# A change to a kernel

A Trainium2 kernel in Tile for eight cores. Each change is traced through the code before it is run; then its result is given, and at the end why.

## The inputs

From the reference program:

~~~python
D_MODEL = 1024
BATCH = 1
SEQ = 256
DEPTH = 2
MIX_WIDTH = D_MODEL
DN_HEAD_DIM = 128
DN_WIDTH = D_MODEL // 2
DN_HEADS = DN_WIDTH // DN_HEAD_DIM
SB_HEAD_DIM = 64
SB_WIDTH = MIX_WIDTH - DN_WIDTH
SB_HEADS = SB_WIDTH // SB_HEAD_DIM
CONV_K = 4
CHUNK = 64
SB_BLOCK = 128
D_FF = 2816
N_EXPERTS = 8
TOP_K = 2
D_FF_EXPERT = 3584
N_DENSE = (DEPTH + 1) // 2
N_MOE = DEPTH // 2
EPS = 1e-6
IN_SPLITS = (DN_WIDTH, DN_WIDTH, DN_WIDTH, DN_WIDTH, DN_HEADS, DN_HEADS, SB_WIDTH, SB_WIDTH, SB_WIDTH)
P_IN = sum(IN_SPLITS)
kernel_name = "hybrid_deltanet_stickbreaking_moe"
_drawn_inputs = setup_float32
def setup_float32(seed: int = 0) -> dict:
    key = jax.random.key(0)
    ks = jax.random.split(key, 19)
    def normal(k, shape, scale):
        return jax.random.normal(k, shape, jnp.float32) * scale
    def gain(k, shape):
        return 1.0 + 0.05 * jax.random.normal(k, shape, jnp.float32)
    x = normal(ks[0], (BATCH, SEQ, D_MODEL), 1.0)
    norm_mix_pre = gain(ks[1], (DEPTH, D_MODEL))
    norm_mix_post = gain(ks[2], (DEPTH, D_MODEL))
    norm_ffn_pre = gain(ks[3], (DEPTH, D_MODEL))
    norm_ffn_post = gain(ks[4], (DEPTH, D_MODEL))
    w_in = normal(ks[5], (DEPTH, D_MODEL, P_IN), D_MODEL ** -0.5)
    conv_w = normal(ks[6], (DEPTH, CONV_K, 3 * DN_WIDTH), CONV_K ** -0.5)
    dn_a_log = jnp.log(jax.random.uniform(ks[7], (DEPTH, DN_HEADS), jnp.float32, 1.0, 16.0))
    dt = jnp.exp(jax.random.uniform(ks[8], (DEPTH, DN_HEADS), jnp.float32, math.log(1e-3), math.log(1e-1)))
    dn_dt_bias = dt + jnp.log(-jnp.expm1(-dt))
    dn_norm_w = gain(ks[9], (DEPTH, DN_HEAD_DIM))
    sb_norm_w = gain(ks[10], (DEPTH, SB_HEAD_DIM))
    w_out = normal(ks[11], (DEPTH, MIX_WIDTH, D_MODEL), MIX_WIDTH ** -0.5)
    ffn_w_gate = normal(ks[12], (N_DENSE, D_MODEL, D_FF), D_MODEL ** -0.5)
    ffn_w_up = normal(ks[13], (N_DENSE, D_MODEL, D_FF), D_MODEL ** -0.5)
    ffn_w_down = normal(ks[14], (N_DENSE, D_FF, D_MODEL), D_FF ** -0.5)
    router_w = normal(ks[15], (N_MOE, D_MODEL, N_EXPERTS), D_MODEL ** -0.5)
    moe_w_gate = normal(ks[16], (N_MOE, N_EXPERTS, D_MODEL, D_FF_EXPERT), D_MODEL ** -0.5)
    moe_w_up = normal(ks[17], (N_MOE, N_EXPERTS, D_MODEL, D_FF_EXPERT), D_MODEL ** -0.5)
    moe_w_down = normal(ks[18], (N_MOE, N_EXPERTS, D_FF_EXPERT, D_MODEL), D_FF_EXPERT ** -0.5)
    return {"x": x, "norm_mix_pre": norm_mix_pre, "norm_mix_post": norm_mix_post,
            "norm_ffn_pre": norm_ffn_pre, "norm_ffn_post": norm_ffn_post, "w_in": w_in,
            "conv_w": conv_w, "dn_a_log": dn_a_log, "dn_dt_bias": dn_dt_bias, "dn_norm_w": dn_norm_w,
            "sb_norm_w": sb_norm_w, "w_out": w_out, "ffn_w_gate": ffn_w_gate, "ffn_w_up": ffn_w_up,
            "ffn_w_down": ffn_w_down, "router_w": router_w, "moe_w_gate": moe_w_gate,
            "moe_w_up": moe_w_up, "moe_w_down": moe_w_down}
def setup_float32(seed=0):
    import zlib
    import numpy as np
    out = dict(_drawn_inputs(seed))
    spreads = {}
    factors = {}
    for name, (base, spread) in spreads.items():
        noise = np.random.default_rng([zlib.crc32(name.encode()), seed]).standard_normal(out[name].shape)
        drawn = base * np.exp(spread * noise) if base else spread * noise
        out[name] = __import__('jax').numpy.asarray(drawn.astype(out[name].dtype))
    for name, factor in factors.items():
        out[name] = (out[name] * factor).astype(out[name].dtype)
    return out
def setup_inputs():
    return {k: jnp.asarray(v).astype(jnp.bfloat16) for k, v in setup_float32(0).items()}
~~~

## The kernel

This version passes the check below. Parts that the changes do not touch are left out, as marked.

~~~python
import math
from concourse import mybir
import concourse.bass as bass
from concourse.kernels.custom_comms.mesh import tile_mesh_einops_device
A = mybir.AluOpType
F = mybir.ActivationFunctionType
BF = mybir.dt.bfloat16
HF = mybir.dt.float16
FP = mybir.dt.float32
I32 = mybir.dt.int32
SYNC = mybir.DependencyInfo(mybir.DependencyClass.Sync, mybir.DependencyReason.DATA)
MESH = ("core_a", "core_b", "hbm")
GROUPS = [list(range(8))]
T = 256
D = 1024
NEG = -30000.0
EPS = 1e-6
FF = 3584
HSCALE = 1.0 / 16.0
def input_shard_spec():
    return {
        "ffn_w_gate": (None, None, MESH),
        "ffn_w_up": (None, None, MESH),
        "ffn_w_down": (None, MESH, None),
        "moe_w_gate": (None, MESH, None, None),
        "moe_w_up": (None, MESH, None, None),
        "moe_w_down": (None, MESH, None, None),
    }
class Kernel:
    def __init__(self, tc, ins, outs):
        self.tc, self.nc, self.ins, self.out = tc, tc.nc, ins, outs[0]
        self.uid = 0
    def nm(self, base):
        self.uid += 1
        return f"{base}_{self.uid}"
    TAGS = {
# ... lines 37 to 40 left out
    def sb(self, tag, shape, dt, pool=None):
        return (pool or self.mix).tile(shape, dt, name=self.nm(tag), tag=self.TAGS.get(tag, tag) if pool is None else tag)
    def ps(self, shape=(128, 512), dt=FP):
        return self.psum.tile(list(shape), dt, name=self.nm("ps"), tag="ps")
    def mm(self, out, lhsT, rhs, start, stop):
        return self.nc.tensor.matmul(out, lhsT, rhs, start=start, stop=stop)
    def warm(self, n, rhs):
        k, cols = rhs.partition_size(), rhs.free_size()
        for _ in range(n):
            self.mm(self.scr[:, 0:cols], self.ident16[0:k], rhs, True, True)
    def act(self, out, in_, func, **kw):
        return self.nc.scalar.activation(out=out, in_=in_, func=func, **kw)
    def tt(self, out, a, b, op, eng=None):
        return (eng or self.nc.vector).tensor_tensor(out=out, in0=a, in1=b, op=op)
    def ts(self, out, a, s1, s2, op0, op1=None, eng=None):
        kw = dict(out=out, in0=a, scalar1=s1, scalar2=s2, op0=op0)
        if op1 is not None:
            kw["op1"] = op1
        return (eng or self.nc.vector).tensor_scalar(**kw)
    def stt(self, out, a, s, b, op0, op1):
        return self.nc.vector.scalar_tensor_tensor(out=out, in0=a, scalar=s, in1=b, op0=op0, op1=op1)
    def cp(self, out, in_, eng=None):
        return (eng or self.nc.vector).tensor_copy(out=out, in_=in_)
    def a2a(self, out, in_):
        tile_mesh_einops_device(self.tc, out, in_, rearrange="R p S f -> S p R f", replica_groups=GROUPS)
    def ag(self, out, in_):
        tile_mesh_einops_device(self.tc, out, in_, repeat="R p f -> S p R f", replica_groups=GROUPS)
    def queue_moe(self):
        wg, wu, wd = (self.ins[k][0, 0] for k in ("moe_w_gate", "moe_w_up", "moe_w_down"))
        q = []
        half = FF // 2
        for h in range(2):
            for k in range(8):
                for dst, src in ((self.mg, wg), (self.mu, wu)):
                    t = dst[k][h]
                    if t is not None:
                        q.append((lambda t=t: t[:], src[k * 128:(k + 1) * 128, h * half:(h + 1) * half]))
        self.pref = q
        self.md = []
    def put_up(self, ap):
        k = self.late_up.pop(0)
        self.mu[k][1] = ap
        self.pref.append((lambda: ap, self.ins["moe_w_up"][0, 0][k * 128:(k + 1) * 128, FF // 2:]))
    def put_down(self, ap):
        k = len(self.md)
        self.md.append(ap)
        self.pref.append((lambda: ap, self.ins["moe_w_down"][0, 0][k * 128:(k + 1) * 128, :]))
    def slots(self, tags, ups, downs):
        half = FF // 2
        ts = [self.big.tile([128, half * ups + 1024 * downs], BF, name=self.nm("slot"), tag=t) for t in tags]
        for t in ts:
            for i in range(ups):
                self.put_up(t[:, half * i:half * i + half])
        for t in ts:
            for i in range(downs):
                self.put_down(t[:, half * ups + 1024 * i:half * ups + 1024 * i + 1024])
    def queue_late(self, pool):
        for i in range(len(self.late_up)):
            self.put_up(pool.tile([128, FF // 2], BF, name=f"mul{i}")[:])
        for i in range(28 - len(self.md)):
            self.put_down(pool.tile([128, 1024], BF, name=f"md{i}")[:])
    def prefetch(self, n, anchor=None):
        for _ in range(min(n, len(self.pref))):
            dst, src = self.pref.pop(0)
            i = self.nc.sync.dma_start(out=dst(), in_=src)
            if anchor is not None:
                self.tc.add_manual_dep(i.ins, anchor.ins.name, SYNC, reason="prefetch pacing")
    def load_win(self, l, extra=lambda: None, late=0):
        nc, big = self.nc, self.big
        w = self.big.tile([128, 8, 578], BF, name=f"win{l}", tag="win")
        src = self.ins["w_in"][l].rearrange("(k p) n -> p k n", p=128)
        p = self.pid_s
        ba = self.sb("ba8", [128, 8, 8], BF, self.const)
        h = p // 2
        loads = [(128, h * 128 + 512, 128), extra, None, (512, p * 64 + 3080, 64), (0, h * 128, 128), (256, p * 64 + 1024, 64),
                 (320, p * 64 + 1536, 64), (384, p * 64 + 2056, 64), (448, p * 64 + 2568, 64)]
        def column(col, off, n):
            return nc.sync.dma_start(out=w[:, :, col:col + n], in_=src[:, :, bass.ds(off, n)])
        for v in loads[:len(loads) - late]:
            if callable(v):
                v()
            elif v is None:
                nc.sync.dma_start(out=ba[:], in_=src[:, :, 2048:2056])
            else:
                column(*v)
        def rest(anchor):
            for v in loads[len(loads) - late:]:
                self.tc.add_manual_dep(column(*v).ins, anchor.ins.name, SYNC, reason="prefetch pacing")
        self.win_rest = rest
        hg = self.pid_g // 2
        nc.gpsimd.tensor_copy(out=w[:, :, 576:577], in_=ba[:, :, bass.ds(hg, 1)])
        nc.gpsimd.tensor_copy(out=w[:, :, 577:578], in_=ba[:, :, bass.ds(hg + 4, 1)])
        return w
    def load_wout(self, l, anchor=None):
        w = self.big.tile([128, 8, 1024], BF, name=f"wout{l}", tag="wout")
        src = self.ins["w_out"][l]
        for o in (0, 64):
            d = self.nc.sync.dma_start(out=w[o:o + 64], in_=src[8 * o:8 * o + 512, :].rearrange("(r p) n -> p r n", p=64))
            if anchor is not None:
                self.tc.add_manual_dep(d.ins, anchor.ins.name, SYNC, reason="prefetch pacing")
        return w
    def constants(self):
        nc, c = self.nc, self.const
        g = nc.gpsimd
        def t(name, n, dt):
            keep = name in ("ones", "eps", "identf", "ident", "ident16", "cf", "lnq")
            return (c if keep else self.mix).tile([128, n], dt, name=name, tag=name)
# ... lines 148 to 154 left out
        nc.vector.memset(zerof[:], 0.0)
        def sel(out, in_, cmp, fill, step=1, base=0, cm=-1, pat=None):
            g.affine_select(out=out, in_=in_, pattern=pat or [[step, 128]], compare_op=cmp, fill=fill, base=base,
                            channel_multiplier=cm)
        self.identf = t("identf", 128, FP)
        sel(self.identf[:], onef[:], A.is_equal, 0.0)
        self.ident = t("ident", 128, BF)
        g.tensor_copy(out=self.ident[:], in_=self.identf[:])
# ... lines 163 to 194 left out
    def constants2(self):
        mstr, b16 = self.late
        self.stt(self.mN16[:], mstr[:], -1.0, b16[:], A.mult, A.mult)
        self.stt(self.mNoff[:], mstr[:], -1.0, self.mN16[:], A.mult, A.subtract)
        self.ts(self.id16s[:], self.identf[:], 1.0 / HSCALE, None, A.mult)
    def params(self, prn):
        nc, ins = self.nc, self.ins
        self.prm = self.const.tile([128, 96], FP, name="prmT", tag="prmT")
        pt = self.ps((128, 1024), BF)
        nc.tensor.transpose(pt[:, 0:16], prn[:], self.ident[0:16, 0:16])
        self.cp(self.prm[:, 0:16], pt[:, 0:16])
    def params2(self):
        nc, ins = self.nc, self.ins
        prm = self.prm0
        s = nc.sync
        p, h = self.pid_s, self.pid_s // 2
        cw = ins["conv_w"].rearrange("l j n -> (l j) n")
        s.dma_start(out=prm[8:16, :], in_=cw[:, bass.ds(h * 128 + 512, 128)])
        s.dma_start(out=prm[0:8, :], in_=cw[:, bass.ds(h * 128, 128)])
        s.dma_start(out=prm[16:24, 0:64], in_=cw[:, bass.ds(p * 64 + 1024, 64)])
    def params3(self, prm):
        nc = self.nc
        pt = self.ps((128, 1024), BF)
        nc.tensor.transpose(pt[:, 0:32], prm[0:32, :], self.ident[0:32, 0:32])
        self.cp(self.prm[:, 64:88], pt[:, 0:24])
        self.ad = self.const.tile([128, 2, 2], FP, name="adc", tag="adc")
        hg = self.pid_g // 2
        for l in range(2):
            nc.gpsimd.tensor_copy(out=self.ad[:, :, l:l + 1], in_=self.ad8[:, :, bass.ds(hg + 4 * l, 1)])
        self.negA = self.const.tile([128, 2], FP, name="negA", tag="negA")
        self.act(self.negA[:], self.ad[:, 0, :], F.Exp)
        self.ts(self.negA[:], self.negA[:], -1.0, None, A.mult)
        self.diag = [self.make_diag(0, (None, nc.gpsimd, nc.gpsimd))]
    def params4(self):
        nc, ins = self.nc, self.ins
        prn = self.const.tile([64, 128], BF, name="prn2", tag="prn2")
        nc.gpsimd.memset(prn[:], 0.0)
        s, p = nc.sync, self.pid_s
        for i, k in enumerate(("norm_mix_post", "norm_ffn_pre", "norm_ffn_post")):
            s.dma_start(out=prn[16 * i:16 * i + 16, :], in_=ins[k].rearrange("l (c p) -> (l c) p", p=128))
        s.dma_start(out=prn[48:50, 0:64], in_=ins["dn_norm_w"][:, bass.ds((p % 2) * 64, 64)])
        s.dma_start(out=prn[48:50, 64:128], in_=ins["sb_norm_w"][:, :])
        s.dma_start(out=prn[50:52, 64:128], in_=ins["dn_norm_w"][:, bass.ds((p % 2) * 64, 64)])
        self.prn2 = prn
    def params5(self):
        prn, nc = self.prn2, self.nc
        pt = self.ps((128, 1024), BF)
        nc.tensor.transpose(pt[:, 0:64], prn[:], self.ident[0:64, 0:64])
        self.cp(self.prm[:, 16:64], pt[:, 0:48])
        self.cp(self.prm[:, 88:92], pt[:, 48:52])
    def make_diag(self, l, eng, anchor=None):
        dq = self.mix.tile([128, 4, 128], BF, name=f"dq{l}", tag="dq")
        dk = self.mix.tile([128, 4, 128], BF, name=f"dk{l}", tag="dk")
        dv = self.mix.tile([64, 4, 64], BF, name=f"dv{l}", tag="dv")
        r = 4 * l
        for (t, n, o), e in zip(((dk, 128, 72), (dq, 128, 64), (dv, 64, 80)), eng):
            for j in range(4):
                i = self.ts(t[:, j, :], self.ident[0:n, 0:n], self.prm[0:n, o + r + j:o + r + j + 1], None, A.mult, eng=e)
                if anchor is not None:
                    self.tc.add_manual_dep(i.ins, anchor.ins.name, SYNC, reason="after the exchange")
        return dq, dk, dv
    def rsqrt(self, out, in_, scale=1.0, post=None):
        t = self.sb("rsq%d" % in_.free_size(), [128, in_.free_size()], FP)
        n = in_.partition_size()
        self.act(t[0:n], in_, F.Ln, bias=self.eps[0:n, 0:1], scale=scale)
        return self.act(out, t[0:n], F.Exp, scale=-0.5)
    def colnorm(self, y):
        sq = self.sb("nsq", [128, 8, 32], BF)
        self.act(sq[:], y, F.Square)
        p = self.ps()
        for c in range(8):
            self.mm(p[:, 0:32], self.ones[:], sq[:, c, :], c == 0, c == 7)
        if self.scr is not None:
            self.warm(5, sq[:].rearrange("p c t -> p (c t)"))
        r = self.sb("nr", [128, 32], FP)
        self.rsqrt(r[:], p[:, 0:32], scale=1.0 / D)
        return r
    def wvec(self, row):
        return self.prm[:, row:row + 8].unsqueeze(2).to_broadcast([128, 8, 32])
    def residual(self, y, l, row):
        r = self.colnorm(y)
        yw = self.sb("yw", [128, 8, 32], FP)
        self.tt(yw[:], y, self.wvec(row + 8 * l), A.mult)
        self.tt(yw[:], yw[:], r[:].unsqueeze(1).to_broadcast([128, 8, 32]), A.mult)
        self.tt(self.x[:], self.x[:], yw[:], A.add)
    def prenorm(self, l, row, pool=None):
        r = self.colnorm(self.x[:])
        xw = self.sb("xw", [128, 8, 32], FP)
        self.tt(xw[:], self.x[:], self.wvec(row + 8 * l), A.mult)
        h = self.sb("hs", [128, 8, 32], HF, pool)
        self.tt(h[:], xw[:], r[:].unsqueeze(1).to_broadcast([128, 8, 32]), A.mult)
        return h
    def residual_prenorm(self, *a):
        with self.tc.manual_schedule(engines={mybir.EngineType.DVE}):
            return self.residual_prenorm_body(*a)
# ... lines 290 to 292 left out
        x, G = self.x, self.nc.gpsimd
# ... lines 294 to 340 left out
        self.anchor = self.tt(h[:], yw2[:], r2[:].unsqueeze(1).to_broadcast(b3), A.mult)
# ... lines 342 to 345 left out
    def gather_h(self, h):
        hr = self.sb("hr", [128, 8, 8, 32], HF, self.const)
        self.warm(21, self.warm_src)
        self.ag(hr[:].rearrange("p r c t -> p r (c t)"), h[:].rearrange("p c t -> p (c t)"))
        return (lambda c: hr[:, :, c, :]), hr
    def relayout(self, hr, pool=None):
        hc = self.sb("hc", [128, 8, 8, 32], HF, pool)
        v = hr[:].rearrange("p r c t -> p c r t")
        self.cp(hc[:, 0:5], v[:, 0:5])
        self.act(hc[:, 5:8], v[:, 5:8], F.Copy)
        return hc[:].rearrange("p c r t -> p c (r t)")
    def mixer(self, *a):
        E = mybir.EngineType
        with self.tc.manual_schedule(engines={E.PE, E.DVE}):
            return self.mixer_body(*a)
    def mixer_body(self, l, w, hmov, hstat, loads):
        nc, mm = self.nc, self.mm
        V, S, G = nc.vector, nc.scalar, nc.gpsimd
        dq, dk, dv = self.diag[l]
        def bc2(m):
            return m[:].unsqueeze(1).to_broadcast([128, 2, 128])
        def v2(ap):
            return ap.rearrange("p (b n) -> p b n", b=2)
        def tok(ap):
            return ap.rearrange("p (s t) -> p s t", s=8)
        def proj(out, off):
            for c in range(8):
                last = mm(out, w[:, c, off:off + 128], hmov(c), c == 0, c == 7)
            return last
# ... lines 375 to 380 left out
        def sig(n, tag, shape):
            e = self.sb(tag, shape, FP)
            def step(i, src=None):
                if i == 0:
                    self.act(e[:], src, F.Exp, scale=-1.0)
                elif i == 1:
                    self.act(e[:], e[:], F.Ln, bias=1.0)
                else:
                    return self.act(e[:], e[:], F.Exp, scale=-1.0)
            return e, step
        def copy(out, in_, scale=1.0):
            self.act(out, in_, F.Copy, scale=scale)
        evs = [copy, self.cp]
        ident16, ident = self.ident16, self.ident
        def level(n, cols, fill, between=lambda: None):
            out = self.sb(f"lv{n}", [128, 2, cols], HF)
            banks = [self.ps() for _ in range(2)]
            fill(0, banks[0])
            between()
            fill(1, banks[1])
            def evac(b):
                evs[b](out[:, b], banks[b][:, 0:cols])
            return out, evac
        def part_proj(out, off, cs):
            for c in cs:
                mm(out, w[:, c, off:off + 128], hmov(c), c == 0, c == 7)
# ... lines 407 to 476 left out
        pvz = self.scrpool.tile([128, 512], FP, name=self.nm("pvz"), tag="scr")
# ... lines 478 to 498 left out
        P = self.sb("P1", [128, 2, 128], HF)
# ... lines 500 to 510 left out
        def qconv(js):
            for j in js:
                mm(pcq[:, 0:256], dq[:, j, :], cq[:, 0, 1 + j:257 + j], j == 0, j == 3)
        qconv((0, 1))
        def lv1(b, p):
            mm(p[:, 0:128], Md[:, b], Nd[:, b], True, True)
            mm(p[:, 128:256], Nd[:, b], Md[:, b], True, True)
# ... lines 518 to 533 left out
        def lv2(b, p):
            N2, M2 = L1[:, b, 0:128], L1[:, b, 128:256]
            mm(p[:, 0:128], M2, N2, True, True)
            mm(p[:, 128:256], N2, M2, True, True)
            mm(p[:, 256:384], M2, P[:, b], True, False)
            mm(p[:, 256:384], ident16[:], P[:, b], False, True)
# ... lines 540 to 557 left out
        R = self.sb("R", [128, 2, 192], HF)
# ... lines 559 to 566 left out
        def lv3(b, p):
            N4, M4, P2 = L2[:, b, 0:128], L2[:, b, 128:256], L2[:, b, 256:384]
            mm(p[:, 0:128], N4, M4, True, True)
            mm(p[:, 128:256], M4, P2, True, False)
            mm(p[:, 128:256], ident16[:], P2, False, True)
# ... lines 572 to 586 left out
        def lv4(b, p):
            M8, P3 = L3[:, b, 0:128], L3[:, b, 128:256]
            mm(p[:, 0:128], M8, P3, True, False)
            mm(p[:, 0:128], ident16[:], P3, False, True)
# ... lines 591 to 604 left out
        def lv5(b, p):
            mm(p[:, 0:128], Mo[:, b], X[:, b], True, True)
            mm(p[:, 128:256], X[:, b], Mo[:, b], True, True)
            mm(p[:, 256:448], X[:, b], R[:, b], True, True)
# ... lines 609 to 616 left out
        def scores(t, last, which=(0, 1)):
            if 0 in which:
                mm(t[:, 0:256], skT[:, 0:128], sqT[:], True, False)
            if 1 in which:
                mm(t[:, 256:384], skT[:, 128:256], sqT[:, 128:256], False, False)
                mm(t[:, 0:128], ident[:], self.sneg[:], False, False)
                mm(t[:, 256:384], ident[:], self.sneg[:], False, last)
        scores(pz, True)
        def lv6(b, p):
            EN, EM, R1 = L5[:, b, 0:128], L5[:, b, 128:256], L5[:, b, 256:448]
            mm(p[:, 0:128], EM, EN, True, True)
            mm(p[:, 128:320], EN, R1, True, False)
            mm(p[:, 128:320], ident16[:], R1, False, True)
# ... lines 630 to 668 left out
        def tk(ap):
            return ap.rearrange("p (s t) -> p s t", s=4)
        def square(b, po):
            self.act(osq[0:64, 128 * b:128 * b + 128], po[0:64, 0:128], F.Square)
        def gated(b, po):
            self.tt(send[0:64, 4 * b:4 * b + 4, 0, :], tk(po[0:64, 0:128]), tk(zw[:, 128 * b:128 * b + 128]), A.mult)
        def stat(b):
            pos = self.ps()
            mm(pos[0:64, 0:128], self.ones[0:64, 0:64], osq[0:64, 128 * b:128 * b + 128], True, True)
            self.anchor = self.act(send[0:64, 4 * b:4 * b + 4, 1, :], tk(pos[0:64, 0:128]), F.Copy)
        zw = self.sb("zw", [64, 256], FP)
        S16s, S32s, pos = [], [], [None, None]
        gl = lambda n: eB[:, 64 * n + 63:64 * n + 64]
        rows = lambda n: slice(64 * (n % 2), 64 * (n % 2) + 64)
        def out(n):
            b, hh = n // 2, n % 2
            o = pos[b][0:64, 64 * hh:64 * hh + 64]
            q = slice(0, 64 + 64 * hh)
            mm(o, vn[q, b, :], aT[q, b, 64 * hh:64 * hh + 64], True, n == 0)
            if n:
                mm(o, S16s[n - 1][:], qd[:, 64 * n:64 * n + 64], False, True)
# ... lines 690 to 694 left out
            def put(t):
                if n == 0:
                    self.cp(t[:], pS[:, 0:64])
                else:
                    self.stt(t[:], S32s[-1][:], gl(n), pS[:, 0:64], A.mult, A.add)
# ... lines 700 to 702 left out
        def value(n):
            pvn = self.ps()
            mm(pvn[:, 0:64], wT[:, n // 2], S16s[-1][:], True, True)
            r = rows(n)
            self.stt(vn[r, n // 2, :], pvn[r, 0:64], na[r, n // 2:n // 2 + 1], u[r, n // 2, :], A.mult, A.add)
        def logw(t):
            mm(pr[:, 0:256], self.nrevtri[:], t[:, 0:256], False, False)
            mm(pr[:, 128:256], self.nones[:], t[:, 256:384], False, False)
            mm(pr[:, 256:384], self.nrevtri[:], t[:, 256:384], False, t is zl)
# ... lines 712 to 716 left out
        W = self.sb("W", [128, 384], HF)
# ... lines 718 to 728 left out
        pb = self.ps()
# ... lines 730 to 740 left out
        pos[0] = self.ps()
# ... lines 742 to 746 left out
        pos[1] = self.ps()
# ... lines 748 to 756 left out
        self.scr = self.scrpool.tile([128, 512], FP, name=self.nm("scr"), tag="scr")
        self.warm(8, osq[:])
        return send
    def outproj(self, l, send, w, n, more=lambda anchor: None):
        recv = self.sb("recv", [128, 8, 2, 32], FP)
        self.a2a(recv[:].rearrange("p r a t -> p r (a t)"), send[:].rearrange("p s a t -> p s (a t)"))
# ... lines 763 to 776 left out
        py = [self.ps() for _ in range(2)]
# ... lines 778 to 807 left out
    def reduce_scatter(self, part, rr, scale, pool=None):
        self.a2a(rr, part)
        if self.scr is not None:
            self.warm(15, part[:, 7, :])
        p = [self.ps() for _ in range(2)]
        ident = self.ident16 if scale == 1.0 else self.id16s
        v = rr if len(rr.shape) == 3 else None
        for i in range(2):
            for r in range(8):
                self.mm(p[i][:, 0:128], ident[:], v[:, r, 128 * i:128 * i + 128], r == 0, r == 7)
        return self.halves(p)
    def halves(self, p):
        return [t[:, 0:128].rearrange("p (c t) -> p c t", c=4) for t in p]
    def square_mul(self, y, sq, yw, w):
        def a(i):
            self.act(sq[:, 4 * i:4 * i + 4], y[i], F.Square)
        def v(i):
            self.tt(yw[:, 4 * i:4 * i + 4], y[i], w[:, 4 * i:4 * i + 4], A.mult)
        a(0)
        v(0)
        a(1)
        v(1)
    def colsum(self, p, src):
        for c in range(8):
            self.mm(p, self.ones[:], src[:, c, :], c == 0, c == 7)
    def ssq_x(self):
        sx = self.sb("nsx", [128, 8, 32], BF)
        self.act(sx[:], self.x[:], F.Square)
        self.pA = self.ps()
        self.colsum(self.pA[:, 0:32], sx)
    def moe(self, *a):
        E = mybir.EngineType
        with self.tc.manual_schedule(engines={E.PE, E.DVE}):
            return self.moe_body(*a)
    def moe_body(self, h, pool, psum):
        nc, tc, mm = self.nc, self.tc, self.mm
        V, S, G = nc.vector, nc.scalar, nc.gpsimd
        def sb(tag, shape, dt):
            return self.sb(tag, shape, dt, pool)
        self.queue_late(pool)
        t14 = pool.tile([128, 7168], BF, name="t14a", tag="t14")
        hr = self.hr2
        gu = [psum.tile([128, 2, 256], FP, name=f"gu{i}") for i in range(3)]
        yp = [psum.tile([128, 2, 256], FP, name=f"yp{i}") for i in range(4)]
        misc = psum.tile([128, 512], FP, name="misc")
        for t in gu:
            for i in range(2):
                mm(t[:, i, :], self.ident16[:], self.warm_src, True, True)
        xnat = self.xnat = sb("xn32", [64, 512], FP)
        pb = gu[2][0:64].rearrange("p a n -> p (a n)")
        for c in range(8):
            nc.tensor.transpose(pb[32 * (c // 4):32 * (c // 4) + 32, 128 * (c % 4):128 * (c % 4) + 128], self.x[:, c, :], self.identf[:])
        self.scr = yp[3][:].rearrange("p a n -> p (a n)")
        self.warm(5, h[:].rearrange("p c t -> p (c t)"))
        lg = misc[:, 0:18].rearrange("p (b e) -> p b e", b=2)
        hc = t14[:, 2048:4096].bitcast(HF).rearrange("p (c r t) -> p c r t", c=8, r=8)
        v = hr.rearrange("p r c t -> p c r t")
        self.prefetch(100, self.anchor2)
        self.cp(hc[:, 0:5], v[:, 0:5])
        self.act(hc[:, 5:8], v[:, 5:8], F.Copy)
        hc = t14[:, 2048:4096].bitcast(HF).rearrange("p (c t) -> p c t", c=8)
        def hs(c, b):
            return hc[:, c, 128 * b:128 * b + 128]
        for b in range(2):
            for c in range(8):
                mm(lg[:, b, :], hs(c, b), self.rw[:, c, :], c == 0, c == 7)
        ls = sb("ls", [128, 2, 9], FP)
        self.cp(ls[:], lg)
        m8 = sb("m8", [128, 2, 8], FP)
        for b in range(2):
            V.max(out=m8[:, b, :], in_=ls[:, b, 0:8])
        own = ls[:, :, 8]
        selh = sb("selh", [128, 2], BF)
        self.tt(selh[:], own, m8[:, :, 1], A.is_ge)
        def half(t, dt):
            return t[:].rearrange("p a n -> p (a n)").bitcast(dt)
        ptr = [half(yp[i], HF) for i in range(3)]
        hn = t14[:, 4096:6144].bitcast(HF).rearrange("p (b d) -> p b d", b=2)
        for c in range(8):
            nc.tensor.transpose(ptr[0][:, 128 * c:128 * c + 128], hs(c, 0), self.ident16[:])
        mm(misc[:, 32:33], self.stri[:], selh[:, 0:1], True, True)
        mm(misc[:, 33:34], self.stri[:], selh[:, 1:2], True, False)
        mm(misc[:, 33:34], self.ones[:], selh[:, 0:1], False, True)
        mm(misc[:, 34:35], self.ones[:], selh[:, 0:1], True, False)
        mm(misc[:, 34:35], self.ones[:], selh[:, 1:2], False, True)
        for c in range(8):
            nc.tensor.transpose(ptr[1 + c // 4][:, 128 * (c % 4):128 * (c % 4) + 128], hs(c, 1), self.ident16[:])
        d = sb("rd", [128, 2, 2], FP)
        sel = sb("sel", [128, 2], FP)
        self.tt(sel[:], own, m8[:, :, 1], A.is_ge)
        self.tt(d[:, 0, :], own, m8[:, :, 0], A.subtract)
        self.tt(d[:, 1, :], m8[:, :, 1], m8[:, :, 0], A.subtract)
        self.act(hn[:, 0, :], ptr[0], F.Copy)
        self.act(hn[:, 1, 0:512], ptr[1][:, 0:512], F.Copy)
        pos = sb("pos", [128, 3], FP)
        self.cp(pos[:], misc[:, 32:35])
        Pm = sb("Pm", [128, 2, 256], HF)
        for b in range(2):
            self.ts(Pm[:, b, :], self.iota[:], pos[:, b:b + 1], sel[:, b:b + 1], A.is_equal, A.mult, eng=(V, G)[b])
        self.cp(hn[:, 1, 512:1024], ptr[2][:, 0:512])
        self.warm(3, h[:].rearrange("p c t -> p (c t)"))
        ed = sb("red", [128, 2, 2], FP)
        self.act(ed[:], d[:], F.Exp)
        S.preload_act_table_set("silu_and_others")
        cnt = sb("cnt", [1, 1], I32)
        self.ts(cnt[:], pos[0:1, 2:3], 1.0, 256.0, A.max, A.min)
        xg = sb("xg", [128, 8, 256], BF)
        gate = sb("gate", [128, 2], FP)
        for c in range(8):
            yb = yp[(3, 2, 0, 1)[c // 2]] if c < 7 else None
            o = yb[:, c % 2, :] if c < 7 else misc[:, 0:256]
            for b in range(2):
                mm(o, hn[:, b, 128 * c:128 * c + 128], Pm[:, b, :], b == 0, b == 1)
            if c in (1, 5):
                self.cp(xg[:, c - 1:c + 1, :], yb[:])
            elif c == 3:
                self.act(xg[:, c - 1:c + 1, :], yb[:], F.Copy)
            elif c == 6:
                self.cp(xg[:, 6, :], o)
            elif c == 7:
                self.act(xg[:, 7, :], o, F.Copy)
            if c == 1:
                self.ts(ed[:, 1, :], ed[:, 1, :], 1.0, None, A.add)
                V.reciprocal(out=ed[:, 1, :], in_=ed[:, 1, :])
                self.tt(gate[:], ed[:, 0, :], ed[:, 1, :], A.mult)
                self.tt(gate[:], gate[:], sel[:], A.mult)
        self.cp(xnat[:], pb)
        Pg = sb("Pg", [128, 2, 256], BF)
        for b in range(2):
            self.ts(Pg[:, b, :], self.iota[:], pos[:, b:b + 1], gate[:, b:b + 1], A.is_equal, A.mult)
        reg = nc.tensor.shape_register(0)
        n = nc.tensor.value_load(cnt[0:1, 0:1], min_val=1, max_val=256)
        nc.tensor.move_shape([reg], [[(1, n)]])
        def dyn(ap):
            return ap.shape_from_register(reg)
        t14 = pool.tile([128, 7168], BF, name="t14b", tag="t14")
        hid = t14[:].rearrange("p (f n) -> p f n", f=28)
        PT = sb("PT", [128, 2, 256], BF)
        for f in range(28):
            t = gu[f % 3]
            h, o = f // 14, (f % 14) * 128
            for i, ws in ((0, self.mg), (1, self.mu)):
                for k in range(8):
                    mm(dyn(t[:, i, :]), ws[k][h][:, o:o + 128], dyn(xg[:, k, :]), k == 0, k == 7)
            sg = pool.tile([128, 256], BF, name=f"msg{f}", tag=f"msg{f % 3}")
            self.act(sg[:], t[:, 0, :], F.Silu)
            self.tt(hid[:, f, :], t[:, 1, :], sg[:], A.mult)
            if f == 4:
                mb = misc[:].bitcast(BF)
                for q in range(2):
                    for b in range(2):
                        nc.tensor.transpose(mb[:, 256 * q + 128 * b:256 * q + 128 * b + 128], Pg[:, b, 128 * q:128 * q + 128], self.ident[:])
                self.cp(PT[:], mb[:, 0:512].rearrange("p (q n) -> p q n", q=2))
        S.preload_act_table_set("natural_log_exp_and_others")
        bank = [yp[i] for i in (0, 2, 3, 1)]
        acc = [bank[c // 2][:, c % 2, :] for c in range(7)] + [gu[1][:, 0, :]]
        def down(c, f):
            mm(dyn(acc[c]), self.md[f][:, 128 * c:128 * c + 128], dyn(hid[:, f, :]), f == 0 and (c % 2 == 0 or c == 7),
               f == 27 and (c % 2 == 1 or c == 6))
        fo = 18
        for f in range(fo):
            for c in range(8):
                down(c, f)
        self.mw_close()
        fin = self.open_fin()
        yT = self.sb("xg", [128, 8, 256], BF, pool)
        t4 = self.sb("mtail", [128, 6144], BF, fin)
        yn = t4[:, 0:2048].rearrange("p (q d) -> p q d", q=2)
        part = t4[:, 2048:4096].bitcast(HF).rearrange("p (s c t) -> p s c t", s=8, c=8)
        ev = [lambda o, i: self.act(o, i, F.Copy), self.cp]
        def D(cs, e):
            for f in range(fo, 28):
                for c in cs:
                    down(c, f)
            if len(cs) == 2:
                ev[e](yT[:, cs[0]:cs[0] + 2, :], bank[cs[0] // 2][:])
            else:
                ev[e](yT[:, cs[0], :], acc[cs[0]])
        def TR(cs, t, e):
            pb = half(t, BF)
            m = len(cs)
            for i, c in enumerate(cs):
                for q in range(2):
                    nc.tensor.transpose(pb[:, 128 * (m * q + i):128 * (m * q + i) + 128], yT[:, c, 128 * q:128 * q + 128], self.ident[:])
            ev[e](yn[:, :, 128 * cs[0]:128 * cs[0] + 128 * m], pb[:, 0:256 * m].rearrange("p (q d) -> p q d", q=2))
        def SC(cs, o, e):
            for i, c in enumerate(cs):
                for q in range(2):
                    mm(o[:, 256 * i:256 * i + 256], yn[:, q, 128 * c:128 * c + 128], PT[:, q, :], q == 0, q == 1)
            m = len(cs)
            ev[e](part[:, :, cs[0]:cs[0] + m, :], o[:, 0:256 * m].rearrange("p (c s t) -> p s c t", c=m, s=8))
# ... lines 999 to 1015 left out
    def run(self):
        tc, nc, ins = self.tc, self.nc, self.ins
        self.pid_s = nc.sync.partition_id()
        self.pid_g = nc.gpsimd.partition_id()
        self.late_up = list(range(8))
        with tc.manual_schedule(engines={mybir.EngineType.Activation}), tc.tile_pool(name="const", bufs=1) as self.const:
            mw_cm = tc.tile_pool(name="mw", bufs=1, side="right")
            mw = mw_cm.__enter__()
            def wt(n, k, h):
                if n == "mu" and h == 1 and k in self.late_up:
                    return None
                return mw.tile([128, FF // 2], BF, name=f"{n}{k}_{h}")
            self.mg = [[wt("mg", k, h) for h in range(2)] for k in range(8)]
            self.mu = [[wt("mu", k, h) for h in range(2)] for k in range(8)]
            big_cm = tc.tile_pool(name="big", bufs=1)
            self.big = big_cm.__enter__()
            with (
                tc.tile_pool(name="mix", bufs=1) as self.mix,
                tc.tile_pool(name="scr", bufs=1, space=bass.MemoryType.PSUM) as self.scrpool,
                tc.tile_pool(name="ps", bufs=7, space=bass.MemoryType.PSUM) as self.psum,
# ... lines 1036 to 1039 left out
            with (
                tc.tile_pool(name="moe", bufs=1, reuse_waits="tile") as pool,
                tc.tile_pool(name="ps2", bufs=1, space=bass.MemoryType.PSUM, reuse_waits="tile") as ps2,
            ):
                self.mw_close = lambda: mw_cm.__exit__(None, None, None)
                fin_cm = tc.tile_pool(name="fin", bufs=1, side="right", reuse_waits="tile")
# ... lines 1046 to 1050 left out
    def front(self):
        tc, nc, ins = self.tc, self.nc, self.ins
# ... lines 1053 to 1056 left out
        prn = self.const.tile([16, 128], BF, name="prn", tag="prn")
        nc.gpsimd.dma_start(out=prn[:], in_=ins["norm_mix_pre"].rearrange("l (c p) -> (l c) p", p=128))
        ad = self.const.tile([128, 2, 8], BF, name="ad", tag="ad")
# ... lines 1060 to 1063 left out
        prm = self.prm0 = self.const.tile([32, 128], BF, name="prm", tag="prm")
# ... lines 1065 to 1067 left out
        self.scr = self.scrpool.tile([128, 512], FP, name=self.nm("scr"), tag="scr")
# ... lines 1069 to 1075 left out
        nc.vector.tensor_tensor_reduce(out=junk2[:, 512:1024], in0=xn[:, 1, 512:1024], in1=xn[:, 1, 512:1024], scale=1.0, scalar=0.0,
                                       op0=A.mult, op1=A.add, accum_out=ssx[:, 2:3])
        self.act(junk2[:, 0:512], xn[:, 1, 0:512], F.Square, accum_out=ssx[:, 1:2])
        self.tt(ssx[:, 1:2], ssx[:, 1:2], ssx[:, 2:3], A.add)
        r0 = self.sb("r0", [128, 2], FP)
        self.rsqrt(r0[:], ssx[:, 0:2], scale=1.0 / D)
        xs = self.sb("xs", [128, 2, 1024], HF)
        for b in range(2):
            self.ts(xs[:, b, :], xn[:, b, :], r0[:, b:b + 1], None, A.mult)
        hT = self.sb("hr", [128, 8, 256], HF, self.const)
        for q in range(4):
            pt = self.ps((128, 1024), HF)
# ... lines 1088 to 1091 left out
            for i in range(2):
                cc = 2 * q + i
                if q == 0 or (q == 2 and i == 0):
                    self.act(hT[:, cc, :], pt[:, 256 * i:256 * i + 256], F.Copy, scale=self.prm[:, cc:cc + 1])
                else:
                    self.ts(hT[:, cc, :], pt[:, 256 * i:256 * i + 256], self.prm[:, cc:cc + 1], None, A.mult)
        self.params3(prm)
        self.constants2()
        self.params4()
        xo = self.sb("xo", [32, 1024], BF)
        nc.sync.dma_start(out=xo[:], in_=ins["x"][0, bass.ds(self.pid_s * 32, 32), :])
        w_out = self.load_wout(0)
        wg = self.big.tile([128, 8, 352], BF, name="fwg", tag="fwg")
        wu = self.big.tile([128, 8, 352], BF, name="fwu", tag="fwu")
        wd = self.big.tile([128, 3, 1024], BF, name="fwd", tag="fwd")
        nc.sync.dma_start(out=wg[:], in_=ins["ffn_w_gate"][0].rearrange("(k p) n -> p k n", p=128))
        nc.sync.dma_start(out=wu[:], in_=ins["ffn_w_up"][0].rearrange("(k p) n -> p k n", p=128))
        nc.sync.dma_start(out=wd[:, 0:2, :], in_=ins["ffn_w_down"][0, 0:256, :].rearrange("(k p) n -> p k n", p=128))
        nc.sync.dma_start(out=wd[0:96, 2, :], in_=ins["ffn_w_down"][0, 256:352, :])
        self.queue_moe()
        def hook():
            self.params5()
            px = self.ps((128, 1024), BF)
            for c in range(8):
                nc.tensor.transpose(px[:, 32 * c:32 * c + 32], xo[:, 128 * c:128 * c + 128], self.ident[0:32, 0:32])
            self.x = self.sb("xT", [128, 8, 32], FP, self.const)
            self.cp(self.x[:], px[:, 0:256].rearrange("p (c t) -> p c t", c=8))
        self.hook = hook
        send = self.mixer(0, w_in, lambda c: hT[:, c, :], lambda c, b: hT[:, c, 128 * b:128 * b + 128], None)
        rwt = self.const.tile([128, 8, 9], BF, name="rw", tag="rw")
        rsrc = ins["router_w"][0].rearrange("(k p) e -> p k e", p=128)
        nc.sync.dma_start(out=rwt[:, :, 0:8], in_=rsrc)
        nc.gpsimd.tensor_copy(out=rwt[:, :, 8:9], in_=rwt[:, :, bass.ds(self.pid_g, 1)])
        self.rw = rwt
        w_in = self.load_win(1, late=4)
        y = self.outproj(0, send, w_out, 3, self.win_rest)
        h = self.residual_prenorm(y, 0, 16, 0, 32)
        self.diag.append(self.make_diag(1, [nc.gpsimd] * 3, self.anchor2))
        hmov, _ = self.gather_h(h)
        w_out = self.load_wout(1, self.anchor2)
# ... lines 1132 to 1150 left out
        onef = self.const.tile([128, 128], FP, name="onef2", tag="onef2")
        nc.vector.memset(onef[:], 1.0)
        self.stri = self.const.tile([128, 128], BF, name="stri", tag="stri")
        nc.gpsimd.affine_select(out=self.stri[:], in_=onef[:], pattern=[[1, 128]], compare_op=A.is_gt, fill=0.0, base=0,
                                channel_multiplier=-1)
        self.iota = self.const.tile([128, 256], FP, name="iota", tag="iota")
        nc.gpsimd.iota(self.iota[:], pattern=[[1, 256]], base=0, channel_multiplier=0, allow_small_or_imprecise_dtypes=True)
        return h
    def tail(self, *a):
        E = mybir.EngineType
        with self.tc.manual_schedule(engines={E.PE, E.DVE}):
            self.tail_body(*a)
    def tail_body(self, part, rr, pool, ps2):
# ... lines 1164 to 1167 left out
        self.ps = lambda shape=(128, 512), dt=FP: ps2.tile(list(shape), dt, name=self.nm("psf"), tag=next(banks))
# ... lines 1169 to 1181 left out
        xn = self.sb("xnat", [64, 512], BF)
        self.stt(xn[:], pt[:], r[:, 0:1], self.xnat[:], A.mult, A.add)
        xa = pool.tile([128, 4096], BF, name="xall", tag="xall")[0:64].rearrange("p (r d) -> p r d", r=8)
# ... lines 1185 to 1188 left out
def kernel(tc, ins, outs):
    Kernel(tc, ins, outs).run()
~~~

## The check

Each version is built for the chip and then run in the instruction-level simulator with its race detector on. The run must end, and the outputs must be finite and agree with the reference within bounds. A version can fail by a data race, a semaphore race, a deadlock, NaN or inf, wrong values, a read of memory that it has not written, or a refusal by the build. The simulator fills memory that was never written with NaN and refuses most reads of bytes that still belong to an earlier tile. Tile gives a tile its slot at its first write; tiles of one tag take their slots in the order in which the code first writes them, while other ready work may be reordered; a deadlock over slots is found when the kernel is built.

## Change 1, to the kernel above

~~~diff
--- before.py
+++ after.py
@@ -95,8 +95,10 @@
             for i in range(downs):
                 self.put_down(t[:, half * ups + 1024 * i:half * ups + 1024 * i + 1024])
     def queue_late(self, pool):
+        downs, self.pref = self.pref, []
         for i in range(len(self.late_up)):
             self.put_up(pool.tile([128, FF // 2], BF, name=f"mul{i}")[:])
+        self.pref += downs
         for i in range(28 - len(self.md)):
             self.put_down(pool.tile([128, 1024], BF, name=f"md{i}")[:])
     def prefetch(self, n, anchor=None):
@@ -131,10 +133,12 @@
         nc.gpsimd.tensor_copy(out=w[:, :, 576:577], in_=ba[:, :, bass.ds(hg, 1)])
         nc.gpsimd.tensor_copy(out=w[:, :, 577:578], in_=ba[:, :, bass.ds(hg + 4, 1)])
         return w
-    def load_wout(self, l, anchor=None):
+    def load_wout(self, l, anchor=None, between=lambda: None):
         w = self.big.tile([128, 8, 1024], BF, name=f"wout{l}", tag="wout")
         src = self.ins["w_out"][l]
         for o in (0, 64):
+            if o:
+                between()
             d = self.nc.sync.dma_start(out=w[o:o + 64], in_=src[8 * o:8 * o + 512, :].rearrange("(r p) n -> p r n", p=64))
             if anchor is not None:
                 self.tc.add_manual_dep(d.ins, anchor.ins.name, SYNC, reason="prefetch pacing")
@@ -871,6 +875,7 @@
         for b in range(2):
             for c in range(8):
                 mm(lg[:, b, :], hs(c, b), self.rw[:, c, :], c == 0, c == 7)
+        self.cp(xnat[:], pb)
         ls = sb("ls", [128, 2, 9], FP)
         self.cp(ls[:], lg)
         m8 = sb("m8", [128, 2, 8], FP)
@@ -903,9 +908,8 @@
         self.cp(pos[:], misc[:, 32:35])
         Pm = sb("Pm", [128, 2, 256], HF)
         for b in range(2):
-            self.ts(Pm[:, b, :], self.iota[:], pos[:, b:b + 1], sel[:, b:b + 1], A.is_equal, A.mult, eng=(V, G)[b])
+            self.ts(Pm[:, b, :], self.iota[:], pos[:, b:b + 1], sel[:, b:b + 1], A.is_equal, A.mult)
         self.cp(hn[:, 1, 512:1024], ptr[2][:, 0:512])
-        self.warm(3, h[:].rearrange("p c t -> p (c t)"))
         ed = sb("red", [128, 2, 2], FP)
         self.act(ed[:], d[:], F.Exp)
         S.preload_act_table_set("silu_and_others")
@@ -913,28 +917,23 @@
         self.ts(cnt[:], pos[0:1, 2:3], 1.0, 256.0, A.max, A.min)
         xg = sb("xg", [128, 8, 256], BF)
         gate = sb("gate", [128, 2], FP)
-        for c in range(8):
-            yb = yp[(3, 2, 0, 1)[c // 2]] if c < 7 else None
-            o = yb[:, c % 2, :] if c < 7 else misc[:, 0:256]
-            for b in range(2):
-                mm(o, hn[:, b, 128 * c:128 * c + 128], Pm[:, b, :], b == 0, b == 1)
-            if c in (1, 5):
-                self.cp(xg[:, c - 1:c + 1, :], yb[:])
-            elif c == 3:
-                self.act(xg[:, c - 1:c + 1, :], yb[:], F.Copy)
-            elif c == 6:
-                self.cp(xg[:, 6, :], o)
-            elif c == 7:
-                self.act(xg[:, 7, :], o, F.Copy)
-            if c == 1:
-                self.ts(ed[:, 1, :], ed[:, 1, :], 1.0, None, A.add)
-                V.reciprocal(out=ed[:, 1, :], in_=ed[:, 1, :])
-                self.tt(gate[:], ed[:, 0, :], ed[:, 1, :], A.mult)
-                self.tt(gate[:], gate[:], sel[:], A.mult)
-        self.cp(xnat[:], pb)
+        out = []
+        for i in range(4):
+            yb = yp[(3, 2, 0, 1)[i]][:] if i < 3 else misc[:].rearrange("p (a n) -> p a n", a=2)
+            out.append(yb)
+        for b in range(2):
+            for c in range(8):
+                mm(out[c // 2][:, c % 2, :], hn[:, b, 128 * c:128 * c + 128], Pm[:, b, :], b == 0 and c % 2 == 0, b == 1 and c % 2 == 1)
+                if b == 1 and c % 2 == 1:
+                    i = c // 2
+                    (self.cp, lambda o, i: self.act(o, i, F.Copy))[i % 2](xg[:, 2 * i:2 * i + 2, :], out[i])
+        self.ts(ed[:, 1, :], ed[:, 1, :], 1.0, None, A.add, eng=G)
+        V.reciprocal(out=ed[:, 1, :], in_=ed[:, 1, :])
+        self.tt(gate[:], ed[:, 0, :], ed[:, 1, :], A.mult, eng=G)
+        self.tt(gate[:], gate[:], sel[:], A.mult, eng=G)
         Pg = sb("Pg", [128, 2, 256], BF)
         for b in range(2):
-            self.ts(Pg[:, b, :], self.iota[:], pos[:, b:b + 1], gate[:, b:b + 1], A.is_equal, A.mult)
+            self.ts(Pg[:, b, :], self.iota[:], pos[:, b:b + 1], gate[:, b:b + 1], A.is_equal, A.mult, eng=G)
         reg = nc.tensor.shape_register(0)
         n = nc.tensor.value_load(cnt[0:1, 0:1], min_val=1, max_val=256)
         nc.tensor.move_shape([reg], [[(1, n)]])
@@ -943,8 +942,10 @@
         t14 = pool.tile([128, 7168], BF, name="t14b", tag="t14")
         hid = t14[:].rearrange("p (f n) -> p f n", f=28)
         PT = sb("PT", [128, 2, 256], BF)
+        def ring(f):
+            return gu[f % 3] if f >= 24 else (gu + [yp[1]])[f % 4]
         for f in range(28):
-            t = gu[f % 3]
+            t = ring(f)
             h, o = f // 14, (f % 14) * 128
             for i, ws in ((0, self.mg), (1, self.mu)):
                 for k in range(8):
@@ -952,7 +953,7 @@
             sg = pool.tile([128, 256], BF, name=f"msg{f}", tag=f"msg{f % 3}")
             self.act(sg[:], t[:, 0, :], F.Silu)
             self.tt(hid[:, f, :], t[:, 1, :], sg[:], A.mult)
-            if f == 4:
+            if f == 7:
                 mb = misc[:].bitcast(BF)
                 for q in range(2):
                     for b in range(2):
@@ -964,7 +965,7 @@
         def down(c, f):
             mm(dyn(acc[c]), self.md[f][:, 128 * c:128 * c + 128], dyn(hid[:, f, :]), f == 0 and (c % 2 == 0 or c == 7),
                f == 27 and (c % 2 == 1 or c == 6))
-        fo = 18
+        fo = 23
         for f in range(fo):
             for c in range(8):
                 down(c, f)
@@ -1097,10 +1098,11 @@
                     self.ts(hT[:, cc, :], pt[:, 256 * i:256 * i + 256], self.prm[:, cc:cc + 1], None, A.mult)
         self.params3(prm)
         self.constants2()
-        self.params4()
         xo = self.sb("xo", [32, 1024], BF)
-        nc.sync.dma_start(out=xo[:], in_=ins["x"][0, bass.ds(self.pid_s * 32, 32), :])
-        w_out = self.load_wout(0)
+        def small():
+            self.params4()
+            nc.sync.dma_start(out=xo[:], in_=ins["x"][0, bass.ds(self.pid_s * 32, 32), :])
+        w_out = self.load_wout(0, between=small)
         wg = self.big.tile([128, 8, 352], BF, name="fwg", tag="fwg")
         wu = self.big.tile([128, 8, 352], BF, name="fwu", tag="fwu")
         wd = self.big.tile([128, 3, 1024], BF, name="fwd", tag="fwd")
~~~

### Trace

1. The hunks, in diff order.
 - `queue_late`: the queued entries of `self.pref` are set aside, the late `moe_w_up` entries go in first, then the set-aside ones, then the remaining downs.
 - `load_wout`: a `between` callback runs between its two DMAs.
 - `moe_body`: `self.cp(xnat[:], pb)` moves up, to just after the `lg` matmuls; `pb` is `gu[2]`.
 - `Pm`: both halves go to VectorE; a `warm(3, ...)` into `yp[3]` is removed.
 - Gather: the loop becomes b-outer over four whole banks, `yp[3]`, `yp[2]`, `yp[0]`, `misc`. `yp[1]` is no longer a gather target.
 - Gate arithmetic and `Pg`: moved to GpSimd, except the reciprocal.
 - `ring(f)`: gate/up banks become `gu[0..2]` plus `yp[1]` for f < 24.
 - The `PT` block moves from f = 4 to f = 7; `fo` goes from 18 to 23.
 - `front`: `params4` and the `xo` load move between the two `w_out` DMAs.

2. `queue_late`. Do the lambdas still name the right tiles? `put_up` does `self.late_up.pop(0)`, sets `self.mu[k][1]` and appends to `self.pref`, now an empty list; then `self.pref += downs`. However, `for i in range(len(self.late_up))` evaluates its length once, so all remaining ups are served. `put_down` numbers by `len(self.md)`, which the swap leaves alone. Every entry remains in the list, and `self.prefetch(100, self.anchor2)` pops up to 100. At most 32 + 8 + 28 = 68 entries exist in all, so none is lost.

3. `load_wout`. `small` runs when `o` is 64. `xo` is allocated before the call and `params4` creates `prn2` itself. Their readers, `params5` and the `xo` transposes in `hook`, are traced later. The default callback serves `load_wout(1, self.anchor2)`. All these DMAs write separate tiles, so their order carries no data.

4. The moved `xnat` copy. Is `pb` complete? The eight transposes fill partitions 0-31 (c = 0..3) and 32-63 (c = 4..7), columns 0-511, before the `lg` matmuls. The next writer of `gu[2]` is f = 2. Tile orders that write after the copy, so the copy reads whole, current data.

5. Gather flags. Each output is [128, 2, 256] fp32, 2048 bytes, one bank. For b = 0, c = 0 has start True and clears the bank's bits; c = 1 has start False and finds its columns' bits clear, so it overwrites. For b = 1, c = 0 and c = 1 both accumulate. The last pair, c = 6 and 7 in `misc`, behaves alike: `misc[:, 0:256]` then `misc[:, 256:512]`. The Trainium skill's PSUM page gives this as a legal idiom: `first_mm` only on the first matmul in the bank, disjoint columns. Evacuation follows b = 1, odd c, when both halves are whole.

6. Old contents of those banks. `ptr[0]` = `yp[0]` is read by the `hn[:, 0, :]` copy, `ptr[2]` = `yp[2]` by the `hn[:, 1, 512:1024]` copy, and `misc` by `ls` and `pos`. All are traced before the gather writes, so each matmul waits for its reader.

7. GpSimd operands. `ed`, `sel`, `gate`, `pos`, `iota`, `Pg` are all SBUF tiles, so the engine's lack of PSUM access is not touched. The `ed` chain crosses VectorE only for the reciprocal, and Tile supplies those waits. `PT` at f = 7 transposes `Pg` into `misc`, whose xg copy was traced earlier.

8. The ring, bank reuse. f = 0, 1, 2, 3 use `gu[0]`, `gu[1]`, `gu[2]`, `yp[1]`; f = 20..23 repeat that; f = 24..27 use `gu[0]`, `gu[1]`, `gu[2]`, `gu[0]`. In `down`, c = 6 takes `yp[1][:, 0, :]`, last used at f = 23, and c = 7 takes `gu[1]`, last used at f = 25. Both are free after their readers, and `down(6, 0)` and `down(7, 0)` have start True. With `fo = 23`, `D` finishes f = 23..27 for every column, so all 28 are summed.

9. The ring, columns. The matmul is `mm(dyn(t[:, i, :]), ...)`, with the shape register set to n, the core's clamped token count. Readers are static: `self.act(sg[:], t[:, 0, :], F.Silu)` and `self.tt(hid[:, f, :], t[:, 1, :], sg[:], A.mult)` read all 256 columns. Top-2 of 8 experts over 256 tokens selects 512 pairs, on average 64 per core; the eight counts cannot all be 256. So on some core n < 256. Who wrote columns n..255?

10. For `gu[0..2]` the answer is printed: `for t in gu: for i in range(2): mm(t[:, i, :], self.ident16[:], self.warm_src, True, True)` fills both halves (`warm_src` supplies the bank half's width). No such fill names `yp`.

11. For `yp[1]`, first candidate: the transposes. `ptr[1]` is its fp16 view of 1024 columns. `ptr[1 + c // 4][:, 128 * (c % 4):...]` with c = 0..3 writes fp16 columns 0-511, bytes 0-1023, which are fp32 columns 0-255, that is `t[:, 0, :]`. So the Silu read finds written bytes, although of an odd meaning.

12. Second candidate: the gather. The list `(3, 2, 0, 1)[i]` is used only for i < 3, and the fourth output is `misc`. `yp[1]` gets nothing. Third: `self.scr` is `yp[3]`, so warming does not reach it. Fourth: `down` comes after the loop.

13. Hence at f = 3, `yp[1][:, 1, :]` has only columns 0..n-1 written, by the up matmuls. With n = 64, bytes 1280-2047 per partition belong to no write of this tile. The `tt` into `hid[:, 3, :]` reads them. Could a previous write excuse it? The bank belonged to a tile of the earlier PSUM pools, or was never written; either is the refused read. The later `dyn(hid[:, f, :])` drops these columns from the result, yet the read happens first.

14. Remaining place: `acc[6]` is read over 256 columns at evacuation, and those bytes were written by the transposes and the ring. The stale tail there is finite fp16 pairs and meets zero rows of `PT`, so it adds nothing wrong.

15. Weighing. Ordering, flags and bank hand-overs close. The one fault is certain on any core with n < 256: the first trip on `yp[1]`, f = 3, reads up-half columns that this tile never received. The expected end is a refused read of unwritten or foreign PSUM bytes; were the bytes NaN and merely carried, it would show as NaN instead, a less likely label.

Verdict before the run: it reads memory that it has not written, or goes out of bounds (chance of passing: 4 in 100).

### Result

The version read memory that it had not written, or went out of bounds.

~~~text
concourse.bass_interp.WorkerFailure: Worker process crashed during simulation: 1 (exit code 1), 2 (exit code 1), 3 (exit code 1), 4 (exit code 1), 5 (exit code 1), 6 (exit code 1), 7 (exit code 1), 8 (exit code 1)
Worker 1 raised RuntimeError: Attempt to read data for psum tensor yp1_1963 (id: 137) accessed memory that's potentially conflicting with
- ps_169_1040 (line 44, id: 63)
- ps_281_1580 (line 44, 
~~~

## Trying a fix

Step 13 found this fault. The refused tile `yp1_1963` (id 137) is `yp[1]`; `ps_169_1040` (id 63) and `ps_281_1580` are earlier owners of its bytes, and the message is cut there. `ring(f)` set it off. The opening fill must cover this bank too, as it covers `gu`.

~~~diff
--- before.py
+++ after.py
@@ -855,5 +855,5 @@
         yp = [psum.tile([128, 2, 256], FP, name=f"yp{i}") for i in range(4)]
         misc = psum.tile([128, 512], FP, name="misc")
-        for t in gu:
+        for t in gu + [yp[1]]:
             for i in range(2):
                 mm(t[:, i, :], self.ident16[:], self.warm_src, True, True)
~~~

The fill writes both halves of `yp[1]` before the fp16 transposes, which overwrite only the first half, so at f = 3 the static reads find finite bytes of this tile. Columns past n are dropped by `dyn` or meet zero rows of `PT`. The bank is claimed earlier, but its former readers precede `moe_body`. No space is added. A fault hidden in the reordered copies or in left-out tail lines remains the main risk. Chance of passing: 88 in 100.

The patched version was refused by the build.

~~~text
(Matmult: I-1980)Source Kernel "test_kernel:timed_kernel"File "kernel.py",line 863 [INTERNAL_ERROR] [NCC_IBIR151] PSUM partition on transpose matrix multiplication outputs must be 0, got partition 32 instead! - Please open a support ticket at https:/issues/new. You may also be able to obtain more information using the 'XLA_IR_DEBUG' and 'XLA_HLO_DEBUG' environment variables.
~~~

### A second try, on top of the first

The refused read of `yp1_1963` no longer shows, but this run does not prove it gone; the build now names another fault. Counted back from the hunk at 875, line 863 is the `nc.tensor.transpose` of `self.x` into `pb`. For c = 4..7 its output starts at `32 * (c // 4)` = 32, where the message wants 0. Neither the change nor the first patch edits this call, and the message does not show why the kernel before the change was accepted with it. The repair tried here is to put the same numbers on partitions 32-63 without transpose mode. The plain product `x.T @ identf` does so: each output is [32, 128], its start partition picks the column tile, and its columns stay disjoint. Keeping the eight [32, 128] outputs and holding all of them at partition 0 would need a second bank and a copy across partitions. Other printed transposes start at partition 0.

~~~diff
--- before.py
+++ after.py
@@ -861,5 +861,5 @@
         pb = gu[2][0:64].rearrange("p a n -> p (a n)")
         for c in range(8):
-            nc.tensor.transpose(pb[32 * (c // 4):32 * (c // 4) + 32, 128 * (c % 4):128 * (c % 4) + 128], self.x[:, c, :], self.identf[:])
+            mm(pb[32 * (c // 4):32 * (c // 4) + 32, 128 * (c % 4):128 * (c % 4) + 128], self.x[:, c, :], self.identf[:], True, True)
         self.scr = yp[3][:].rearrange("p a n -> p (a n)")
         self.warm(5, h[:].rearrange("p c t -> p (c t)"))
~~~

An ordinary fp32 matmul carries no transpose mode, so the named rule no longer applies, while shapes, bank and readers stay as they were. Each product is a single overwriting group, so clearing bits in the quadrant loses no sum. The fill of `yp[1]` stays. Risks are the rounding of an fp32 matmul against an exact transpose, which the bounds should absorb, and a similar transpose in the left-out tail lines that the build has yet to name. Chance of passing: 77 in 100.

The patched version passed the check.

The first fault's refusal is absent from the passing run, and the build no longer names the transpose. The patch cures the read by writing both halves of `yp[1]`. It keeps the whole change and gives up transpose mode for the eight `pb` outputs. "must cover this bank" is too strong: a full-width gather into `yp[1]` would also do. The first hunk alone was refused by the build, and the second was not run without the first; the patched version was not run on a chip.

## Why change 1 failed

The deciding rule is the check's own: most reads, this one included, may not touch bytes that still belong to an earlier tile, even where the values are dropped later. Before the change the gate/up loop used only `gu`, which the opening matmuls fill in full; in the printed lines `yp[1]` was read in half 0 alone.

By the printed code a chip would not be harmed by this read: the stale columns reach only `hid` columns from n on, and `dyn(hid[:, f, :])` never takes them. Not run on a chip.

The second refusal is the build's: by its message, this transpose's output in PSUM must start at partition 0. The kernel before the change held the same transpose line and passed, so the runs do not show what made the rule apply. They show only that the build accepted the plain matmul in its place.

The trace in hindsight. Steps 9 to 13 decided it and hold.

Step 3 is false in "All these DMAs write separate tiles": the two `w_out` DMAs write one tile, and the six of `params4` all write `prn2`. Their regions are disjoint, so the conclusion that their order carries no data stands.

Step 10's "`warm_src` supplies the bank half's width" rested on a left-out line. Step 15's doubt between a refused read and carried NaN is settled: the read was refused. Step 4 took the transposes to partitions 32-63 as sound; the build refused them after the first patch, though not in the kernel before the change. The patched version does without them.

To carry over. When a PSUM tile joins a ring whose matmuls write a run-time column count but whose readers take the full width, check that every column that the readers take was written under that tile's own name before the first read.
